# A change to a kernel

A Trainium2 kernel in raw Bass. Each change is traced through the code before it is run; then its result is given, and at the end why.

## The inputs

From the reference program:

~~~python
D_MODEL = 1024
BATCH = 1
SEQ = 256
DEPTH = 2
MIX_WIDTH = D_MODEL
A_HEADS = 8
A_HEAD_DIM = 64
IDX_HEADS = 8
IDX_DIM = 64
TOPK_MAX = 256
Q_BLOCK = 128
B_HEADS = 4
B_KEY_DIM = 64
B_VAL_DIM = 128
GATE_RANK = 16
GATE_TAU = 16.0
CHUNK = 64
D_FF = 2816
N_EXPERTS = 8
TOP_K_EXPERTS = 2
MOE_BLOCK = 256
N_DENSE = (DEPTH + 1) // 2
N_MOE = DEPTH // 2
DN_ALPHA = (2 * DEPTH) ** 0.25
DN_BETA = (8 * DEPTH) ** -0.25
NORM_EPS = 1e-5
A_Q_W = A_HEADS * A_HEAD_DIM
A_K_W = A_HEAD_DIM
A_V_W = A_HEAD_DIM
I_Q_W = IDX_HEADS * IDX_DIM
I_K_W = IDX_DIM
I_W_W = IDX_HEADS
B_Q_W = B_HEADS * B_KEY_DIM
B_K_W = B_HEADS * B_KEY_DIM
B_V_W = B_HEADS * B_VAL_DIM
B_G_W = B_HEADS * B_VAL_DIM
B_A_W = GATE_RANK
SEG_WIDTHS = (A_Q_W, A_K_W, A_V_W, I_Q_W, I_K_W, I_W_W, B_Q_W, B_K_W, B_V_W, B_G_W, B_A_W)
VALUE_SEGS = (2, 8)
PROJ_WIDTH = A_Q_W + A_K_W + A_V_W + I_Q_W + I_K_W + I_W_W + B_Q_W + B_K_W + B_V_W + B_G_W + B_A_W
kernel_name = 'hybrid_dsa_gla_deepnorm_moe'
def setup_inputs(seed: int = 0) -> dict:
    key = jax.random.key(seed)
    ks = jax.random.split(key, 20)
    f32 = jnp.float32
    nrm = lambda k, shape: jax.random.normal(k, shape, f32)
    col_scale = jnp.concatenate([
        jnp.full((w,), DN_BETA if i in VALUE_SEGS else 1.0, f32) for i, w in enumerate(SEG_WIDTHS)])
    return {
        'x': nrm(ks[0], (BATCH, SEQ, D_MODEL)),
        'c': nrm(ks[1], (BATCH, D_MODEL)),
        'w_in': nrm(ks[2], (DEPTH, D_MODEL, PROJ_WIDTH)) * (D_MODEL ** -0.5) * col_scale,
        'w_a2': nrm(ks[3], (DEPTH, GATE_RANK, B_HEADS * B_KEY_DIM)) * (GATE_RANK ** -0.5),
        'b_a': 0.1 * nrm(ks[4], (DEPTH, B_HEADS * B_KEY_DIM)),
        'gla_norm_g': 1.0 + 0.1 * nrm(ks[5], (DEPTH, B_VAL_DIM)),
        'w_out': nrm(ks[6], (DEPTH, MIX_WIDTH, D_MODEL)) * (MIX_WIDTH ** -0.5) * DN_BETA,
        'w_mod': nrm(ks[7], (DEPTH, D_MODEL, 6 * D_MODEL)) * (D_MODEL ** -0.5) * 0.1,
        'b_mod': 0.01 * nrm(ks[8], (DEPTH, 6 * D_MODEL)),
        'ln_g': 1.0 + 0.1 * nrm(ks[9], (DEPTH, 2, D_MODEL)),
        'ln_b': 0.02 * nrm(ks[10], (DEPTH, 2, D_MODEL)),
        'ffn_w_gate': nrm(ks[11], (N_DENSE, D_MODEL, D_FF)) * (D_MODEL ** -0.5),
        'ffn_w_up': nrm(ks[12], (N_DENSE, D_MODEL, D_FF)) * (D_MODEL ** -0.5),
        'ffn_w_down': nrm(ks[13], (N_DENSE, D_FF, D_MODEL)) * (D_FF ** -0.5) * DN_BETA,
        'w_router': nrm(ks[14], (N_MOE, D_MODEL, N_EXPERTS)) * (D_MODEL ** -0.5),
        'b_router': 0.01 * nrm(ks[15], (N_MOE, N_EXPERTS)),
        'moe_w_gate': nrm(ks[16], (N_MOE, N_EXPERTS, D_MODEL, D_FF)) * (D_MODEL ** -0.5),
        'moe_w_up': nrm(ks[17], (N_MOE, N_EXPERTS, D_MODEL, D_FF)) * (D_MODEL ** -0.5),
        'moe_w_down': nrm(ks[18], (N_MOE, N_EXPERTS, D_FF, D_MODEL)) * (D_FF ** -0.5) * DN_BETA,
    }
def setup_inputs(seed=0):
    import zlib
    import numpy as np
    out = dict(_drawn_inputs(seed))
    spreads = {}
    factors = {'b_a': 4.067, 'b_mod': 2.701, 'b_router': 21.744}
    for name, (base, spread) in spreads.items():
        noise = np.random.default_rng([zlib.crc32(name.encode()), seed]).standard_normal(out[name].shape)
        drawn = base * np.exp(spread * noise) if base else spread * noise
        out[name] = __import__('jax').numpy.asarray(drawn.astype(out[name].dtype))
    for name, factor in factors.items():
        out[name] = (out[name] * factor).astype(out[name].dtype)
    return out
~~~

## The kernel

This version passes the check below. Parts that the changes do not touch are left out, as marked.

~~~python
from contextlib import ExitStack
import concourse.bass as bass
from concourse import mybir
F32 = mybir.dt.float32
F32R = mybir.dt.float32r
I32 = mybir.dt.int32
ALU = mybir.AluOpType
ACT = mybir.ActivationFunctionType
AX = mybir.AxisListType
P = 128
D = 1024
KT = D // P
T = 256
TT = T // P
DEPTH = 2
# ... lines 16 to 28 left out
WMAX = 1024
NRAW = 14
# ... lines 31 to 34 left out
PER_EXPERT, FIRST = 35, 8
PER_PAIR = 2 * PER_EXPERT
# ... lines 37 to 50 left out
              (BV, 256), (BV + 256, 256), (BG, 256), (BG + 256, 256)]
NIN = len(W_IN_UNITS)
W_OUT_ORDER = (0, 2, 1, 3)
NU = NIN + len(W_OUT_ORDER)
# ... lines 55 to 61 stand in the diff
ROWS_DENSE, ROWS_MIX1 = 24, 64
ROWS_AT_STEP = (0, 5, 5, 5, 5, 4, 4, 4, 4, 4, 0)
MOD_AT_STEP = {3: 5, 5: 6, 6: 7, 8: 8}
FIRST_ROWS = [(1, k) for k in range(4)] + [(a, k + 4 * a) for k in range(4) for a in (1, 0)] + [(0, k) for k in range(4, 8)]
X_AFTER = (9, 11)
HF0, HF1, YC0, YC1, X0 = range(5)
NROWBUF = X0 + 8
# ... lines 69 to 75 stand in the diff
YT_BANK, YT_PAIR = (6, 7, 0, 3), (2, 3, 0, 1)
HEAD_GROUPS = [(0, range(p, 8, 2), 128) for p in range(2)] + [(1, range(g + p, g + p + 4, 2), 256) for g in (0, 4) for p in range(2)]
NG = len(HEAD_GROUPS)
def hybrid_decoder(nc, x, c, w_in, w_a2, b_a, gla_norm_g, w_out, w_mod, b_mod, ln_g, ln_b,
# ... lines 80 to 82 left out
    with ctx:
        top = [16640]
        def place(name, shape, dt=F32, at=None):
            size = 4
            for n in shape[1:]:
                size *= n
            size = (size + 31) // 32 * 32
            if at is None:
                at = top[0]
                top[0] += size
            return nc.alloc_sbuf_tensor_at(name, shape, dt, offset=at)
        def sem(name):
            return ctx.enter_context(nc.semaphore(name))
        x_sb = place("x_sb", [P, TT, D])
# ... lines 97 to 103 left out
        ycat = place("ycat", [P, TT, D])
        rows_at = top[0]
        g_row = place("g_row", [P, D])
        lng_row = place("lng_row", [P, D])
        lnb_row = place("lnb_row", [P, D])
        hidT_at = top[0]
# ... lines 110 to 127 left out
        modT = place("modT", [P, DEPTH * 48])
        ln_mod = place("ln_mod", [P, 3, 2, KT], at=stage_at)
        c_act = place("c_act", [P, KT])
# ... lines 131 to 151 left out
        over = top[0]
# ... lines 153 to 199 left out
        pT1 = place("pT1", [P, 16, P], at=hfull_at)
# ... lines 201 to 212 left out
        mod_first = place("mod_first", [P, KT, 2 * D], at=over)
        top[0] = spare_at
        mod_acc = [place(f"mod_acc{i}", [P, D]) for i in range(2)]
        assert top[0] <= 229344, top[0]
        mod_row = [[place(f"mod_row{l}_{i}", [P, D], at=at) for i, at in enumerate(
            [hfull_at, hfull_at + 4096, ycat_at, ycat_at + 4096] + [over + (32 if l else 48) * 1024 + 4096 * j for j in range(4 if l else 8)]
            + [over + 56 * 1024, over + 60 * 1024, over + 64 * 1024] * l)]
            for l in range(DEPTH)]
        u_at = [over - 48 * 1024, over - 40 * 1024, over - 8 * 1024, hidT_at]
        uh_at = [over - 32 * 1024, over - 24 * 1024, over - 16 * 1024]
        u_raw = [place(f"u_raw{i}", [P, KT, UNITC], at=at) for i, at in enumerate(u_at)]
        u_low = [place(f"u_low{i}", [P, KT, UNITC], F32R, at=at) for i, at in enumerate(u_at)]
        u_high = [place(f"u_high{i}", [P, KT, UNITC], F32R, at=at) for i, at in enumerate(uh_at)]
        raw_at = [over + 8192 * i for i in (0, 1, 2, 3, 6, 7, 8, 9, -6, -5, -4, -3, -2, -1)]
        assert over + 80 * 1024 <= end
        raw_w = [place(f"raw_w{i}", [P, 2, WMAX], at=raw_at[i]) for i in range(NRAW)]
        one_P = place("one_P", [P, TT, 2, SLOTS], F32R, at=over + 40 * 1024)
        heT = [place(f"heT{i}", [P, GROUPS, 8, 32], at=hidT_at + 3072 * i) for i in range(2)]
        he = place("he", [P, GROUPS, 256], at=hidT_at + 8192)
        xg = place("xg", [P, 2, KT, SLOTS], at=hTH_at)
        y_sum = place("y_sum", [P, D], at=hTL_at)
        last_G = place("last_G", [P, TT, GROUPS, P], at=hTL_at)
# ... lines 235 to 240 stand in the diff
        xL0 = place("xL0", [P, D], F32R, at=over + 36 * 1024)
        xL1 = place("xL1", [P, D], F32R, at=hfull_at + 4096)
        xH, xL = [xH0, xH1], [xL0, xL1]
        XB, XB_ORDER = ((4, 5), (6, 3)), ((0, 0), (1, 0), (1, 1), (0, 1))
        yH = place("yH", [P, D], F32R, at=hfull_at)
        yL = place("yL", [P, D], F32R, at=spare_at + 4096)
        gate3_row = mod_acc[0]
        bank = [ctx.enter_context(nc.psum_tensor(f"bank{i}", [P, 512], F32)) for i in range(8)]
        s = {}
        for name in """const c_ld x_ld stage_ld stage2_ld small_ld rows_ld wa2_ld pads stageT cols_rd cact mod_sum ik row_rd mod_ps modT x_ln xT_ps hfull hT_H hT_L
            brow_ld gn_ld wH wL proj evac idx_ps relu idxacc dve_chain act_chain pool_chain z_ps az decay
            qe ke kx_e kfac_rd gla_in hfull_a lnm wo at_ps at_sb at_msk o_ps ssq rms lg_ps lg_sb nmax pexp pt_ps pt_sb pv_ps ycat
# ... lines 253 to 265 stand in the diff
            return range(n, n + ROWS_AT_STEP[q])
        def row_landed(n):
            return 16 + 16 * sum(ROW_BUF[i] == ROW_BUF[n] for i in range(n + 1))
        def row_before(n):
# ... lines 270 to 291 left out
        def landed(first, g, ends):
            total = 0
            for i in range(first, g + 1, NRAW):
                n = i - FIRST
                q = n % PER_EXPERT
                down = DOWN_AT[0] <= q < GU_AT[2] or DOWN_AT[1] <= q < GU_AT[3] or q >= (DOWN_AT[2] if not ends or n < PER_EXPERT else GU_AT[3])
                total += 16 if n >= 0 and down else 32
            return total
        def slot_landed(pr, n, ends):
            g = FIRST + n
            return pr * landed(g, g + PER_PAIR - NRAW, False) + landed(g % NRAW, g, ends)
        @block.sync
        def _(sp):
            for i, (a, k) in enumerate(FIRST_ROWS):
                sp.dma_start(mod_first[:, k, a * D:(a + 1) * D], w_mod[0, k * P:(k + 1) * P, a * D:(a + 1) * D]).then_inc(mod_ld[i], 16)
# ... lines 307 to 311 left out
            def load_mod_rows(*rows):
                for n in rows:
                    m, l, a, k = MOD_ROWS[n]
                    mix = int(n >= ROWS_MIX1)
                    before = row_before(n)
                    if before is not None:
                        sp.wait_ge(s["row_rd"], before + 1)
                    if n == 0:
# ... lines 320 to 333 stand in the diff
                        sp.wait_ge(s["x_ln"], 2)
                    if n == ROWS_MIX1:
                        sp.wait_ge(s["x_ln"], 4)
                    sp.dma_start(mod_row[mix][ROW_BUF[n]][:], w_mod[l, k * P:(k + 1) * P, a * D:(a + 1) * D])\
                        .then_inc(row_ld[ROW_BUF[n]], 16)
            def unit_load(l, u):
                if u >= 4:
                    sp.wait_ge(s["proj"], l * NU + u - 3)
                elif l:
                    if u < 2:
                        sp.wait_ge(s["f_guL"], 2 * (STEPS - 2))
                    elif u == 2:
                        sp.wait_ge(s["f_gu"], 2 * (STEPS - 1))
                    else:
                        sp.wait_ge(s["f_d"], 4 * STEPS)
                for src, at in unit_parts(l, u):
# ... lines 350 to 356 stand in the diff
                    load_mod_rows(*rows_after_unit[l].get(u, ()))
            mixer_loads(0)
            def dense_gu(q):
                if q == 0:
                    sp.wait_ge(s["yT_L"], 4)
                elif q == 1:
                    sp.wait_ge(s["proj"], NU)
                elif q == 2:
                    sp.wait_ge(s["row_rd"], 22)
# ... lines 366 to 372 left out
            load_mod_rows(*range(14, ROWS_DENSE))
            dense_gu(0)
            dense_gu(1)
            for q in range(STEPS):
                if 1 <= q < STEPS - 1:
                    dense_gu(q + 1)
                if q >= 2:
                    sp.wait_ge(s["f_dL"], 2 * (q - 1))
                sp.dma_start(raw_d[q % 2][:], ffn_w_down[0, q * FC:(q + 1) * FC, :].rearrange("(k p) f -> p k f", p=P))\
# ... lines 382 to 390 stand in the diff
            def load_gate_up(e, pr, n, c):
                f = slice(CHUNK_AT[c], CHUNK_AT[c] + CHUNK_W[c])
                for k in range(KT):
                    i = (FIRST + n + k) % NRAW
                    slot_free(pr, n + k)
                    rows = slice(k * P, (k + 1) * P)
                    sp.dma_start(raw_w[i][:, 0, 0:CHUNK_W[c]], mg[e, rows, f]).then_inc(m_ld[i], 16)
                    sp.dma_start(raw_w[i][:, 1, 0:CHUNK_W[c]], mu[e, rows, f]).then_inc(m_ld[i], 16)
            def load_down(e, pr, n, c):
                for a in (1, 0, *range(2, TILES[c] // 2)):
                    i = (FIRST + n + a) % NRAW
                    if a:
                        slot_free(pr, n + a)
                    first = CHUNK_AT[c] + a * 256
                    sp.dma_start(raw_w[i][:].rearrange("p j d -> p (j d)"),
                                 md[e, first:first + 256, :].rearrange("(p j) d -> p (j d)", j=2)).then_inc(m_ld[i], 16)
            def expert_loads(e, pr, par, following):
                n = par * PER_EXPERT
                for cc in (1, 2, 3):
                    if cc < 3:
                        load_gate_up(e, pr, n + GU_AT[cc], cc)
                    elif following is not None:
# ... lines 413 to 417 left out
            load_gate_up(0, 0, -FIRST, 0)
# ... lines 419 to 424 left out
            n_last = sp.value_load(npass_i[0:1, 1:2], min_val=LAST1, max_val=LAST2)
            with sp.If(npass > 1):
                with sp.Fori(1, npass) as p:
                    pair_loads(last, p * (NE // 2) - 1, 0)
# ... lines 429 to 434 stand in the diff
            sp.wait_ge(s["stored"], 16 * TT)
        @block.gpsimd
        def _(pool):
            n = [0]
            def link(ins):
                n[0] += 1
                ins.then_inc(s["pool_chain"], 1)
                pool.wait_ge(s["pool_chain"], n[0])
# ... lines 443 to 464 left out
            pool.memset(tick[:, 0:1], 0.0).then_inc(s["m_used"], FREE)
# ... lines 466 to 468 left out
            def load_rows(ph):
                l, k = ph // 2, ph % 2
                pool.dma_start(lng_row[:], ln_g[l, k:k + 1, :].broadcast_to([P, D])).then_inc(s["rows_ld"], 16)
                pool.dma_start(lnb_row[:], ln_b[l, k:k + 1, :].broadcast_to([P, D])).then_inc(s["rows_ld"], 16)
            def norm_power(ph):
                for t in range(TT):
                    pool.wait_ge(s["mv"], ph * TT + t + 1)
                    link(pool.tensor_scalar(veps[:, t:t + 1], mv[:, t, 1:2], EPS, None, ALU.add))
                    rows = pool.tensor_tensor(rstd[:, t:t + 1], veps[:, t:t + 1], half_neg[:, 0:1], ALU.pow)
                    if ph < 3:
                        link(rows)
                        rows = pool.tensor_scalar(shift_n[:, t:t + 1], mv[:, t, 0:1], rstd[:, t:t + 1], -1.0, ALU.mult, ALU.mult)
                    rows.then_inc(s["rstd"], 1)
            def gate_bias(l, a, row):
                pool.dma_start(row[:], b_mod[l:l + 1, a * D:(a + 1) * D].broadcast_to([P, D])).then_inc(s["brow_ld"], 16)
# ... lines 484 to 507 left out
            pool.wait_ge(s["mod_ps"], 10)
# ... lines 509 to 512 left out
            pool.memset(ycat[:], 0.0).then_inc(s["m_acc"], 4)
            pool.wait_ge(s["m_end"], 1)
# ... lines 515 to 517 left out
        def _(act):
            A = nc.scalar.activation
            n = [0]
            def link(ins):
                n[0] += 1
                ins.then_inc(s["act_chain"], 1)
                act.wait_ge(s["act_chain"], n[0])
            act.wait_ge(s["c_ld"], 16)
            A(c_act[:], c_col[:], ACT.Silu).then_inc(s["cact"], 1)
# ... lines 527 to 614 left out
            def mixer(l):
# ... lines 616 to 662 left out
                act.wait_ge(s["row_rd"], 68 if l else 8)
# ... lines 664 to 723 left out
            def silu_chunk(pr, par, cc):
                E, w = pr * 2 + par, HALF[cc % 3]
                act.wait_ge(s["m_used"], pr * PER_PAIR + (FIRST + par * PER_EXPERT + GU_AT[cc] + KT if cc else KT) + FREE)
                if not isinstance(E, int) or E or cc:
                    act.wait_ge(s["m_tH"], E * 9 + 3 * cc)
                for g in range(GROUPS):
                    A(he[:, g, 0:w].rearrange("s (j b c) -> s j b c", b=2, c=32),
                      bank[g][:, 0:w].rearrange("s (j c b) -> s j b c", b=2, c=32), ACT.Silu).then_inc(s["m_silu"], 1)
# ... lines 732 to 735 left out
            def expert_rows(E, pr, n):
                act.wait_ge(s["m_used"], pr * PER_PAIR + FIRST + n + FREE)
                for g in range(GROUPS):
                    for h in range(2):
                        last = A(y_sum[32 * g:32 * g + 32, h * 512:h * 512 + 512], bank[3 + g][64 * h:64 * h + 32, :], ACT.Copy)
                    last.then_inc(s["m_y0"], 1)
                act.wait_ge(s["m_y1"], E + 1)
                for h in range(2):
                    cc = slice(h * 512, h * 512 + 512)
                    A(yH[0:SLOTS, cc], y_sum[0:SLOTS, cc], ACT.Copy).then_inc(s["m_yH"], 1)
            def slots_of_tokens(E):
                act.wait_ge(s["m_st"], E + 1)
                A(one_S[0:SLOTS, :], bank[7][0:SLOTS, 0:T], ACT.Copy).then_inc(s["m_S"], 1)
# ... lines 749 to 758 left out
            def act_expert(pr, par, final, ends):
                E = pr * 2 + par
                expert_rows(E, pr, par * PER_EXPERT)
                slots_of_tokens(E)
                silu_chunk(pr, par, 1)
                silu_chunk(pr, par, 2)
                if par and not final:
                    for r in range(4):
                        gathered(pr * 4 + 4, r)
                if not ends:
                    silu_chunk(pr, par, 3)
            act.wait_ge(s["npass"], 1)
            n_last = act.value_load(npass_i[0:1, 1:2], min_val=LAST1, max_val=LAST2)
            with act.Fori(0, n_last) as pr:
# ... lines 773 to 780 stand in the diff
            act.wait_ge(s["m_st"], n_last * 2 + 3)
            A(last_S[:, 0:2, :], bank[6][:].rearrange("p (g t) -> p g t", g=2), ACT.Copy)
            A(last_S[:, 2, :], bank[7][:, 0:T], ACT.Copy).then_inc(s["m_S"], 1)
        @block.tensor
        def _(pe):
            mm = nc.tensor.matmul
            def mm4(out_ap, lhsT, rhs, start, stop):
                for q in range(4):
                    p = slice(32 * q, 32 * q + 32)
                    last = mm(out_ap[p], lhsT[:, p], rhs, start=start, stop=stop)
# ... lines 791 to 812 left out
            def gate_sum(m, banks):
                for h, b in enumerate(banks):
                    last = mm(bank[b][:], ones[:, 0:P], mod_acc[m % 2][:, h * 512:(h + 1) * 512], start=True, stop=True)
                last.then_inc(s["mod_ps"], 1)
# ... lines 817 to 831 left out
            sum_chunk(ycat[:, 0, :], bank[6][:, 0:KT]).then_inc(s["mod_ps"], 1)
# ... lines 833 to 921 left out
            def mixer(l):
# ... lines 923 to 966 left out
                for h in range(B_HEADS):
                    e = slice(h * B_DV, (h + 1) * B_DV)
                    last = mm(bank[6][:, e], at_sb[:, 0, e], bv[:, 0, e], start=True, stop=True)
                last.then_inc(s["o_ps"], 1)
                for h in range(B_HEADS):
                    e = slice(h * B_DV, (h + 1) * B_DV)
                    mm(bank[7][:, e], at_sb[:, 1, e], bv[:, 1, e], start=True, stop=False)
                    last = mm(bank[7][:, e], at_sb[:, 2, e], bv[:, 0, e], start=False, stop=True)
# ... lines 975 to 978 left out
                last.then_inc(s["pv_ps"], 1)
# ... lines 980 to 995 left out
                last.then_inc(s["pv_ps"], 1)
# ... lines 997 to 1000 left out
                for part in (range(4, 8), range(0, 4)):
                    pe.wait_ge(s["yT_L"], 4 * l + (2 if part[0] else 4))
                    for i in range(2):
                        project_out(l, i, part)
                pe.wait_ge(s["row_rd"], 72 if l else 8)
                gate_sum(10 if l else 2, (1, 2))
                for t in range(TT):
                    for i in (2, 3):
                        project_out(l, i, range(4, 8), (t,))
                        project_out(l, i, range(0, 4), (t,))
                        if l == 0 and i == 2 + t:
# ... lines 1012 to 1020 stand in the diff
                return last
            def hidden_transposes(t, b):
                for j in range(2):
# ... lines 1024 to 1034 left out
            def gate_up_plain(t):
                for i, (k, raw) in enumerate((("g", raw_g), ("u", raw_u))):
                    pe.wait_ge(f_ld[k][1], 16)
                    for kt in KT_ORDER:
                        if i == 0:
                            token_tile(1, t, kt)
                        last = mm(bank[t][:, i * FC:(i + 1) * FC], hfull[:, kt, t * P:(t + 1) * P], raw[1][:, kt, :],
# ... lines 1042 to 1045 left out
            for q in range(STEPS):
# ... lines 1047 to 1070 left out
                if q < STEPS - 1:
                    pe.wait_ge(s["f_hid"], 2 * q + 1)
                    if q in MOD_AT_STEP:
                        m = MOD_AT_STEP[q]
                        pe.wait_ge(s["row_rd"], (m - 1) * KT)
                        pe.wait_ge(s["f_tL"], 2 * q)
                        sum_chunk(mod_acc[m % 2], bank[4][:, T:T + KT]).then_inc(s["mod_ps"], 1)
# ... lines 1078 to 1082 left out
            for t in range(2):
# ... lines 1084 to 1087 left out
                if t == 0:
# ... lines 1089 to 1091 left out
                    pe.wait_ge(s["row_rd"], ROWS_MIX1)
                    gate_sum(9, (0, 1))
                pe.wait_ge(s["f_tL"], 2 * q + 1 + t)
                for j in range(2):
                    pe.wait_ge(s["f_dL"], 2 * q + j + 1)
# ... lines 1097 to 1103 stand in the diff
                for k in range(4):
                    last = nc.tensor.transpose(bank[XB[t][h]][:, k * P:(k + 1) * P], hfull[:, 4 * h + k, t * P:(t + 1) * P], ident[:])
                last.then_inc(s["xb_ps"], 1)
# ... lines 1107 to 1126 left out
            def gather(r, b=6):
                for i in range(2):
                    kt = 2 * r + i
                    for j, part in enumerate((xH, xL)):
                        for t in range(TT):
                            last = mm(bank[b][:, i * 2 * SLOTS:(i + 1) * 2 * SLOTS], part[t][:, kt * P:(kt + 1) * P],
                                      one_P[:, t].rearrange("p i n -> p (i n)"), start=(j == 0 and t == 0), stop=(j == 1 and t == TT - 1))
                last.then_inc(s["xg_ps"], 1)
            def scatter(i, b):
                t, h = i // 2, i % 2
                tok, cc = slice(t * P, (t + 1) * P), slice(h * 512, (h + 1) * 512)
                mm(bank[b][:], one_S[0:SLOTS, tok], yH[0:SLOTS, cc], start=True, stop=False)
                mm(bank[b][:], one_S[0:SLOTS, tok], yL[0:SLOTS, cc], start=False, stop=True).then_inc(s["m_sc"], 1)
            def gate_up_tile(pr, n, k, c, i, ends=False):
                W = raw_w[(FIRST + n) % NRAW]
                pe.wait_ge(m_ld[(FIRST + n) % NRAW], slot_landed(pr, n, ends))
                cols = W[:, :, 0:CHUNK_W[c]].rearrange("k m (j r) -> k m j r", r=256)
                for g in range(GROUPS):
                    for q in range(4):
                        last = mm(bank[g][32 * q:32 * q + 32, 0:2 * HALF[c]].rearrange("s (m j r) -> s m j r", m=2, r=64),
                                  xg[:, i, k, 32 * g:32 * g + 32], cols[:, :, :, 64 * q:64 * q + 64], start=(k == 0), stop=(k == KT - 1))
                last.then_inc(s["m_used"], 1)
            def down_pairs(E, pr, par, n, c, pairing, ends):
                pe.wait_ge(s["m_tH"], E * 9 + 3 * c + 3)
                for a in range(TILES[c] // 2):
                    if pairing:
                        if a == 0:
                            pe.wait_ge(s["m_acc"], E * 4 + 8)
# ... lines 1155 to 1158 left out
                    W = raw_w[(FIRST + n + a) % NRAW]
                    pe.wait_ge(m_ld[(FIRST + n + a) % NRAW], slot_landed(pr, n + a, ends))
                    for g in range(GROUPS):
                        for q in range(4):
                            h, b = q // 2, q % 2
                            last = mm(bank[3 + g][32 * q:32 * q + 32, :], heT[(par + c) % 2][:, g, 2 * a + b, :], W[:, b, h * 512:(h + 1) * 512],
                                      start=(c == 0 and a == 0), stop=(c == 2 and a == TILES[c] // 2 - 1))
                    last.then_inc(s["m_used"], 1)
            def slot_transposes(E):
                pe.wait_ge(s["m_oS"], E + 1)
                for t in range(TT):
                    last = nc.tensor.transpose(bank[7][0:SLOTS, t * P:(t + 1) * P], one_G[:, t, :], ident[:])
                last.then_inc(s["m_st"], 1)
# ... lines 1172 to 1177 left out
            for k in range(KT):
                if k % 2 == 0:
                    pe.wait_ge(s["xg"], k // 2 + 1)
                gate_up_tile(0, k - FIRST, k, 0, 0)
            pe.wait_ge(s["npass"], 1)
            n_last = pe.value_load(npass_i[0:1, 1:2], min_val=LAST1, max_val=LAST2)
            def pe_expert(pr, par, final, ends):
                E = pr * 2 + par
                for cc in (1, 2, 3):
                    if cc < 3 or not ends:
                        if cc == 3 and par:
                            pe.wait_ge(s["xg"], pr * 4 + 8)
                        pe.wait_ge(s["m_hid"], E * 9 + 3 * cc)
                        for k in range(KT):
                            gate_up_tile(pr, par * PER_EXPERT + GU_AT[cc] + k, k, cc % 3, par if cc < 3 else 1 - par, ends)
                            if cc == 1 and k == 1:
                                pe.wait_ge(s["m_acc"], E * 4 + 4)
                                slot_transposes(E)
                            if cc == 1 and k == 4:
                                pe.wait_ge(s["m_S"], E + 1)
                                pe.wait_ge(s["m_yL"], E * 2 + 2)
                                scatter(0, 6)
                                scatter(1, 7)
                            if cc == 2 and k == 2:
                                pe.wait_ge(s["m_acc"], E * 4 + 6)
# ... lines 1203 to 1205 left out
                    if cc == 3 and ends:
                        pe.wait_ge(s["m_acc"], E * 4 + 8)
                        pe.wait_ge(s["m_oS"], E + 2)
                        for g in range(GROUPS):
# ... lines 1210 to 1215 stand in the diff
                pe_expert(pr, 1, False, False)
            pe_expert(n_last, 0, True, False)
            pe_expert(n_last, 1, True, True)
            n_done = n_last * 2 + 2
            pe.wait_ge(s["m_S"], n_done + 1)
            for t in range(TT):
                for g in range(GROUPS):
                    if t == 0:
                        pe.wait_ge(s["m_y1"], n_done + g + 1)
                    for h in range(2):
                        half = slice(64 * h, 64 * h + 64)
                        last = mm(bank[(6, 0)[t] + h][:], last_S[half, g, t * P:(t + 1) * P], y_last[half, g, :],
                                  start=(g == 0), stop=(g == GROUPS - 1))
                        if g == GROUPS - 1:
                            last.then_inc(s["m_sc"], 1)
        @block.vector
        def _(dve):
            V = nc.vector
            n = [0]
            def link(ins):
                n[0] += 1
                ins.then_inc(s["dve_chain"], 1)
                dve.wait_ge(s["dve_chain"], n[0])
            def conditioning(l, a, o):
                c0 = 48 * l + 8 * a
                return V.scalar_tensor_tensor(out=modT[:, c0:c0 + 8], in0=o, scalar=0.0 if a % 3 == 0 else 1.0,
                                              in1=cols[:, c0:c0 + 8], op0=ALU.add, op1=ALU.add)
            dve.wait_ge(s["cact"], 1)
            before = [0, 0]
            for i, (a, k) in enumerate(FIRST_ROWS):
                dve.wait_ge(mod_ld[i], 16)
                w, acc = mod_first[:, k, a * D:(a + 1) * D], ycat[:, a, :]
                if k == 0:
                    last = V.tensor_scalar(acc, w, c_act[:, 0:1], None, ALU.mult)
                else:
                    dve.wait_ge(s["dve_chain"], before[a])
                    last = V.scalar_tensor_tensor(out=acc, in0=w, scalar=c_act[:, k:k + 1], in1=acc,
                                                  op0=ALU.mult, op1=ALU.add)
# ... lines 1254 to 1263 left out
            dve.wait_ge(s["mod_ps"], 1)
            for a in range(2):
                last = conditioning(0, a, bank[6][:, a * KT:(a + 1) * KT])
            last.then_inc(s["modT"], 1)
            dve.wait_ge(s["modT"], 1)
            def gate_apply(m, banks, row):
                dve.wait_ge(s["mod_ps"], m)
                dve.wait_ge(s["brow_ld"], 16 * (GATES[m] + 1))
                for h, b in enumerate(banks):
                    cc = slice(h * 512, (h + 1) * 512)
                    last = V.scalar_tensor_tensor(out=row[:, cc], in0=bank[b][:], scalar=1.0, in1=row[:, cc],
                                                  op0=ALU.add, op1=ALU.add)
                last.then_inc(s["modT"], 1)
            def modulate_first():
                for kt in range(KT):
                    dve.wait_ge(s["xT_ps"], kt // 2 + 1)
                    V.tensor_scalar(hfull[:, kt, :], bank[kt // 2][:, (kt % 2) * T:(kt % 2 + 1) * T],
                                    modT[:, 8 + kt:9 + kt], modT[:, kt:kt + 1], ALU.mult, ALU.add).then_inc(s["hfull"], 1)
            def modulate(ph, t):
                dve.wait_ge(s["xT_ps"], 4 * ph + 2 * t + 2)
                b = bank[TOKEN_BANK[ph][t][0]]
                for kt in range(4):
                    V.tensor_scalar(hfull[:, kt, t * P:(t + 1) * P], b[:, kt * P:(kt + 1) * P], ln_mod[:, ph - 1, 0, kt:kt + 1],
                                    ln_mod[:, ph - 1, 1, kt:kt + 1], ALU.mult, ALU.add).then_inc(s["hfull"], 1)
            def norm_and_modulation(ph):
                base = 48 * ((ph + 1) // 2) + 24 * ((ph + 1) % 2)
                sc = modT[:, base + 8:base + 16]
                V.tensor_tensor(ln_mod[:, ph, 0, :], ln_cols[:, 8 * ph:8 * ph + 8], sc, ALU.mult)
                link(V.tensor_tensor(ln_mod[:, ph, 1, :], ln_cols[:, 32 + 8 * ph:40 + 8 * ph], sc, ALU.mult))
                V.tensor_tensor(ln_mod[:, ph, 1, :], ln_mod[:, ph, 1, :], modT[:, base:base + 8], ALU.add).then_inc(s["lnm"], 1)
# ... lines 1294 to 1300 left out
            def condition_rows(rows):
                for n in rows:
                    m, l, a, k = MOD_ROWS[n]
                    row, acc = mod_row[int(n >= ROWS_MIX1)][ROW_BUF[n]], mod_acc[m % 2][:]
                    dve.wait_ge(row_ld[ROW_BUF[n]], row_landed(n))
                    if n:
                        dve.wait_ge(s["row_rd"], n)
                    if k == 0:
                        if m >= 4:
                            dve.wait_ge(s["mod_ps"], m - 2)
                        last = V.tensor_scalar(acc, row[:], c_act[:, 0:1], None, ALU.mult)
                    else:
                        last = V.scalar_tensor_tensor(out=acc, in0=row[:], scalar=c_act[:, k:k + 1], in1=acc,
                                                      op0=ALU.mult, op1=ALU.add)
                    last.then_inc(s["row_rd"], 1)
# ... lines 1316 to 1322 left out
            def layer_norm(ph, terms):
                dve.wait_ge(s["modT"], (2, 9, 10)[ph])
# ... lines 1325 to 1327 left out
                for t in range(TT):
                    terms(t)
                    link(V.scalar_tensor_tensor(out=ycat[:, t, :], in0=x_sb[:, t, :], scalar=ALPHA, in1=ycat[:, t, :],
                                                op0=ALU.mult, op1=ALU.add))
                    for h in range(2):
                        last = V.bn_stats(stats[:, t, h, :], ycat[:, t, h * 512:(h + 1) * 512])
                    link(last)
                    V.bn_aggr(mv[:, t, :], stats[:, t]).then_inc(s["mv"], 1)
                    if ph == 0 and t == 0:
                        dve.wait_ge(s["mod_ps"], 4)
# ... lines 1338 to 1345 stand in the diff
                    low_of_tokens(ph + 1)
            def norm_out(ph):
                for t in range(TT):
                    dve.wait_ge(s["x_n"], TT * ph + t + 1)
                    link(V.tensor_tensor(x_sb[:, t, :], ycat[:, t, :], lng_row[:], ALU.mult))
                    V.tensor_tensor(x_sb[:, t, :], x_sb[:, t, :], lnb_row[:], ALU.add).then_inc(s["x_ln"], 1)
            def indexer(l):
                for k, (t, heads, keys) in enumerate(HEAD_GROUPS):
                    dve.wait_ge(s["relu"], l * NG + k + 1)
                    for i, h in enumerate(heads):
# ... lines 1356 to 1358 left out
                        else:
                            last = V.scalar_tensor_tensor(out=score[t][:], in0=src, scalar=iw[:, t, h:h + 1],
                                                          in1=score[t][:], op0=ALU.mult, op1=ALU.add)
# ... lines 1362 to 1365 left out
                for t in range(TT):
                    last = V.tensor_tensor(score[t][:], score[t][:], ahead[:, P:T] if t == 0 else ahead[:], ALU.add)
                link(last)
            def select(t, halfway=None):
# ... lines 1370 to 1375 left out
                link(V.tensor_tensor(dsel[t][:], score[t][:], dist[:, P:T] if t == 0 else dist[:], ALU.add))
            def decay(l):
                dve.wait_ge(s["z_ps"], l + 1)
                dve.wait_ge(s["az"], l + 1)
                for pr in range(2):
                    last = V.tensor_scalar(dec1[:, pr, :], bank[6][:, pr * T:(pr + 1) * T],
                                           cols[:, 104 + 2 * l + pr:105 + 2 * l + pr], 0.0, ALU.add, ALU.min)
# ... lines 1383 to 1385 left out
                for pr in range(2):
                    last = V.tensor_tensor_scan(bT[:, pr, :], ones[:], dec1[:, pr, :], 0.0, ALU.mult, ALU.add)
# ... lines 1388 to 1433 left out
            def attended(l, t, b):
                dve.wait_ge(s["pv_ps"], l * TT + t + 1)
# ... lines 1436 to 1446 left out
            def mixer(l):
# ... lines 1448 to 1458 left out
                else:
                    condition_rows(range(0, 2))
                low_unit(l, U_IQ1)
                if l == 0:
                    condition_rows(range(2, 4))
# ... lines 1464 to 1469 left out
                condition_rows(range(64, 66) if l else range(4, 6))
# ... lines 1471 to 1479 left out
                condition_rows(range(66, 69) if l else range(6, 9))
# ... lines 1481 to 1490 left out
                for i, b in enumerate(YT_BANK):
                    dve.wait_ge(s["yT_H"], 4 * l + i + 1)
                    k = slice(2 * YT_PAIR[i], 2 * YT_PAIR[i] + 2)
                    V.tensor_tensor(hT_L[:, k, :], bank[b][:].rearrange("p (a t) -> p a t", a=2),
                                    hT_H[:, k, :].bitcast(F32), ALU.subtract).then_inc(s["yT_L"], 1)
                    if i == 1:
# ... lines 1497 to 1507 stand in the diff
                    for h in range(2):
                        dve.wait_ge(s["proj" if t else "wo"], l * NU + NIN + 3 + h if t else 2 * l + 1 + h)
                        cc = slice(h * 512, (h + 1) * 512)
# ... lines 1511 to 1528 left out
            for q in range(STEPS):
# ... lines 1530 to 1548 left out
                condition_rows(step_rows(q))
                dve.wait_ge(s["f_tH"], 2 * q + 1)
                if q in MOD_AT_STEP:
                    conditioning(*MODS[MOD_AT_STEP[q] - FIRST_MOD], bank[4][:, T:T + KT]).then_inc(s["modT"], 1)
# ... lines 1553 to 1558 left out
            gate_apply(9, (0, 1), g_row)
# ... lines 1560 to 1587 left out
            V.tensor_tensor(sel[:], oh1[:], oh2[:], ALU.add).then_inc(s["sel"], 1)
# ... lines 1589 to 1618 left out
            link(V.tensor_scalar(npass_f[:, 1:2], npass_f[:, 0:1], float(SLOTS), 1.0, ALU.is_gt, ALU.add))
            for p in range(2, PASSES):
                link(V.tensor_scalar(npass_f[:, 2:3], npass_f[:, 0:1], float(p * SLOTS), None, ALU.is_gt))
                link(V.tensor_tensor(npass_f[:, 1:2], npass_f[:, 1:2], npass_f[:, 2:3], ALU.add))
            link(V.tensor_scalar(npass_f[:, 2:3], npass_f[:, 1:2], NE / 2.0, -1.0, ALU.mult, ALU.add))
            V.tensor_copy(npass_i[:], npass_f[:, 1:3]).then_inc(s["npass"], 1)
            dve.wait_ge(s["expd"], 1)
            link(V.tensor_scalar(v2[:, 4, :], v2[:, 3, :], 1.0, None, ALU.add))
# ... lines 1627 to 1631 left out
            for p in range(PASSES):
                last = V.tensor_tensor(gate_tab[:, :, 1 + p * NE:1 + (p + 1) * NE], gate[:], tmp[:], ALU.add)
            norm_out(2)
            def hidden_chunk(pr, par, cc):
                E, w = pr * 2 + par, HALF[cc % 3]
                def blocks(g):
                    dve.wait_ge(s["m_hid"], E * 9 + 3 * cc + (g + 1))
                    V.transpose(heT[(par + cc) % 2][:, g, 0:w // 32, :].rearrange("s n c -> s (n c)"), he[:, g, 0:w]).then_inc(s["m_tH"], 1)
                for g in range(GROUPS):
                    dve.wait_ge(s["m_silu"], E * 9 + 3 * cc + g + 1)
                    h = he[:, g, 0:w].rearrange("s (j b c) -> s j b c", b=2, c=32)
                    V.tensor_tensor(h, h, bank[g][:, w:2 * w].rearrange("s (j c b) -> s j b c", b=2, c=32), ALU.mult).then_inc(s["m_hid"], 1)
# ... lines 1644 to 1646 left out
            def expert_rows(E):
                for g in range(GROUPS):
                    dve.wait_ge(s["m_y0"], E * GROUPS + (g + 1))
                    for h in range(2):
                        a = y_sum[32 * g:32 * g + 32, h * 512:h * 512 + 512]
                        last = V.tensor_tensor(a, a, bank[3 + g][64 * h + 32:64 * h + 64, :], ALU.add)
                last.then_inc(s["m_y1"], 1)
                for h in range(2):
                    dve.wait_ge(s["m_yH"], E * 2 + (h + 1))
                    cc = slice(h * 512, (h + 1) * 512)
                    V.tensor_tensor(yL[0:SLOTS, cc], y_sum[0:SLOTS, cc], yH[0:SLOTS, cc].bitcast(F32), ALU.subtract)\
                        .then_inc(s["m_yL"], 1)
            def accumulate(E, quarters, banks):
                for i, b in zip(quarters, banks):
                    t, h = i // 2, i % 2
                    a = ycat[:, t, h * 512:(h + 1) * 512]
                    dve.wait_ge(s["m_sc"], E * 4 + (i + 1))
                    if i == 0:
                        dve.wait_ge(s["m_acc"], E * 4 + 4)
# ... lines 1666 to 1671 stand in the diff
                expert_rows(E)
                accumulate(E, (0, 1), (6, 7))
                hidden_chunk(pr, par, 1)
# ... lines 1675 to 1682 stand in the diff
            with dve.Fori(0, n_last) as pr:
                dve_expert(pr, 0, False, False)
                dve_expert(pr, 1, False, False)
            n_done = n_last * 2 + 2
            dve.wait_ge(s["xg"], n_done * 2)
            V.memset(tick[:, 6:7], 0.0).then_inc(s["m_end"], 1)
            dve_expert(n_last, 0, True, False)
            dve_expert(n_last, 1, True, True)
            for t in range(TT):
                last = V.tensor_scalar(last_G[:, t].rearrange("p g (q s) -> p g q s", q=4),
                                       slot_id[:, 0:SLOTS].rearrange("p (g s) -> p g s", g=GROUPS).unsqueeze(2).broadcast_to([P, GROUPS, 4, 32]),
# ... lines 1694 to 1699 stand in the diff
                                            op0=ALU.mult, op1=ALU.add))
            dve.wait_ge(s["g3"], 2)
            dve.wait_ge(s["m_used"], n_last * PER_PAIR + FIRST + PER_PAIR - KT + FREE)
            for g in range(GROUPS):
                V.tensor_tensor(y_last[:, g, :], bank[3 + g][:], gate3_half[:], ALU.mult).then_inc(s["m_y1"], 1)
            for t in range(TT):
                accumulate(n_done, (2 * t, 2 * t + 1), ((6, 7), (0, 1))[t])
                dve.wait_ge(s["m_acc"], n_done * 4 + 6 + 2 * t)
# ... lines 1708 to 1717 left out
            for t in range(TT):
                dve.wait_ge(s["rstd"], 3 * TT + t + 1)
                V.scalar_tensor_tensor(out=x_sb[:, t, :], in0=x_sb[:, t, :], scalar=rstd[:, t:t + 1], in1=lnb_row[:],
                                       op0=ALU.mult, op1=ALU.add).then_inc(s["x_ln"], 1)
_INS = ["x", "c", "w_in", "w_a2", "b_a", "gla_norm_g", "w_out", "w_mod", "b_mod", "ln_g", "ln_b",
        "ffn_w_gate", "ffn_w_up", "ffn_w_down", "w_router", "b_router", "moe_w_gate", "moe_w_up", "moe_w_down"]
_OUTS = [((1, T, D), "float32")]
# ... lines 1725 to 1739 left out
~~~

## The check

Each version is built for the chip and then run in the instruction-level simulator with its race detector on. The run must end, and the outputs must be finite and agree with the reference within bounds. A version can fail by a data race, a semaphore race, a deadlock, NaN or inf, wrong values, a read of memory that it has not written, or a refusal by the build. The simulator fills memory that was never written with NaN and refuses most reads of bytes that still belong to an earlier tile.

## Change 1, to the kernel above

~~~diff
--- before.py
+++ after.py
@@ -55,7 +55,7 @@
 PLAIN = 2
 NSPLIT = NU - PLAIN
 KW = 200
-MODS = [(0, 2), (0, 3), (0, 4), (1, 0), (1, 1), (1, 3), (1, 4), (0, 5), (1, 2), (1, 5)]
+MODS = [(0, 2), (0, 3), (0, 4), (1, 0), (1, 1), (1, 3), (1, 4), (0, 5), (1, 2)]
 FIRST_MOD = 2
 GATES = {2: 0, 9: 1, 10: 2, 11: 3}
 MOD_ROWS = [(m + FIRST_MOD, l, a, k) for m, (l, a) in enumerate(MODS) for k in range(KT)]
@@ -69,7 +69,7 @@
 HF, YC = [HF0, HF1], [YC0, YC1]
 ROW_BUF = (YC + YC + YC + HF + [YC0, X0 + 4, X0 + 2, X0 + 3] + HF + [X0 + i for i in range(8)] + HF
            + (HF + YC) * 10
-           + YC + HF + [YC0, X0 + 6, X0 + 4, X0 + 5] + HF + [X0 + i for i in range(4)] + HF)
+           + YC + HF + [YC0, X0 + 6, X0 + 4, X0 + 5])
 PT_BANK = (6, 7, 0, 1, 3, 0)
 TOKEN_BANK = {1: ((1, 2), (4, 5)), 2: ((0, 1), (2, 3)), 3: ((1, 2), (0, 3))}
 KT_ORDER = (4, 5, 6, 7, 0, 1, 2, 3)
@@ -235,6 +235,8 @@
         gate3_half = place("gate3_half", [P, 512], at=hTL_at + 4096)
         last_S = place("last_S", [P, GROUPS, T], at=hTH_at)
         y_last = place("y_last", [P, GROUPS, 512], at=hfull_at)
+        gate3_acc = place("gate3_acc", [P, D], at=over + 42 * 1024)
+        ones_late = place("ones_late", [P, P], at=hidT_at + 8192 + 3072)
         score, dsel, prob, relu = [score0, score1], [dsel0, dsel1], [prob0, prob1], [relu_a, relu_b]
         xH0 = place("xH0", [P, D], F32R, at=rows_at)
         xH1 = place("xH1", [P, D], F32R, at=over + 32 * 1024)
@@ -253,13 +255,14 @@
             yT_ps yT_H yT_L mv rstd x_n g3 stored
             f_guH f_guL f_gu f_silu f_hid f_t f_tH f_tL f_dH f_dL f_d
             rt_ps lg8 expd sel rank_ps npass lg_rd xb_ps xsplit xsplitL G xg_ps xg
-            m_used m_silu m_hid m_tH m_oS m_st m_S m_sc m_acc m_y0 m_y1 m_yH m_yL m_end""".split():
+            m_used m_silu m_hid m_tH m_oS m_st m_S m_sc m_acc m_y0 m_y1 m_yH m_yL m_end g_rows""".split():
             s[name] = sem("s_" + name)
         row_ld = [sem(f"s_row_ld{i}") for i in range(NROWBUF)]
         mod_ld = row_ld + [sem(f"s_mod_ld{i}") for i in range(NROWBUF, len(FIRST_ROWS))]
         w_ld = [sem(f"s_w_ld{i}") for i in range(4)]
         f_ld = {k: [sem(f"s_f_ld_{k}{i}") for i in range(3)] for k in "gud"}
         m_ld = [sem(f"s_m_ld{i}") for i in range(NRAW)]
+        g_ld = [sem(f"s_g_ld{i}") for i in range(4)]
         block = ctx.enter_context(nc.Block())
         def step_rows(q):
             n = ROWS_DENSE + sum(ROWS_AT_STEP[:q])
@@ -320,14 +323,12 @@
                         sp.wait_ge(s["mod_ps"], 1)
                     if n in (6, 66):
                         sp.wait_ge(s["proj"], mix * NU + U_KEYS + 1)
-                    if n in (12, 72):
-                        sp.wait_ge(s["pv_ps"], 2 * mix + 2)
+                    if n == 12:
+                        sp.wait_ge(s["pv_ps"], 2)
                     if n in (9, 69):
                         sp.wait_ge(s["at_ps"], 3 * mix + 3)
                     if n == 14:
                         sp.wait_ge(s["pv_ps"], 2)
-                    if n == 74:
-                        sp.wait_ge(s["yT_L"], 8)
                     if n == ROWS_DENSE:
                         sp.wait_ge(s["hT_L"], 4)
                         sp.wait_ge(s["f_gu"], 2)
@@ -350,7 +351,7 @@
                     sp.dma_start(u_raw[u % 4][:, :, at:at + src.shape[-1]], src.rearrange("(k p) f -> p k f", p=P))\
                         .then_inc(w_ld[u % 4], 16)
             rows_after_unit = ({3: (0, 1), 4: (2, 3), 5: (4, 5), 8: (6, 7), 9: (8, 9, 10, 11), 15: (12, 13)},
-                               {5: (64, 65), 8: (66, 67), 9: (68, 69, 70, 71), 15: (72, 73)})
+                               {5: (64, 65), 8: (66, 67), 9: (68, 69, 70, 71)})
             def mixer_loads(l):
                 for u in range(NU):
                     unit_load(l, u)
@@ -382,9 +383,8 @@
                     .then_inc(f_ld["d"][q % 2], 16)
                 load_mod_rows(*step_rows(q))
             mixer_loads(1)
-            load_mod_rows(*range(74, len(MOD_ROWS)))
             mg, mu, md = moe_w_gate[0], moe_w_up[0], moe_w_down[0]
-            sp.wait_ge(s["yT_L"], 8)
+            sp.wait_ge(s["row_rd"], len(MOD_ROWS))
             def slot_free(pr, n):
                 if not isinstance(pr, int) or pr or n >= NRAW - FIRST:
                     sp.wait_ge(s["m_used"], pr * PER_PAIR + FIRST + n - NRAW + 1 + FREE)
@@ -429,6 +429,11 @@
                     with sp.Fori(0, last) as pair:
                         pair_loads(pair, p * (NE // 2) + pair, pair * 2 + 2)
             pair_loads(last, n_last, None)
+            for i in range(4):
+                n = PER_PAIR - KT + i
+                slot_free(n_last, n)
+                sp.dma_start(raw_w[(FIRST + n) % NRAW][:], w_mod[1, 2 * i * P:2 * (i + 1) * P, 5 * D:6 * D].rearrange("(j p) d -> p j d", p=P))\
+                    .then_inc(g_ld[i], 16)
             for t in range(TT):
                 sp.wait_ge(s["x_ln"], 7 + t)
                 sp.dma_start(out[0, t * P:(t + 1) * P, :], x_sb[:, t, :]).then_inc(s["stored"], 16)
@@ -773,8 +778,8 @@
                 act_expert(pr, 0, False, False)
                 act_expert(pr, 1, False, False)
             act_expert(n_last, 0, True, False)
+            act_expert(n_last, 1, True, True)
             act.wait_ge(s["modT"], 11)
-            act_expert(n_last, 1, True, True)
             for h in range(2):
                 p = slice(64 * h, 64 * h + 64)
                 A(gate3_half[p, :], gate3_row[p, h * 512:(h + 1) * 512], ACT.Copy).then_inc(s["g3"], 1)
@@ -1012,9 +1017,6 @@
                             m = i + 1
                             pe.wait_ge(s["row_rd"], (m - 1) * KT)
                             sum_chunk(mod_acc[m % 2], bank[3 * t][:, 0:KT]).then_inc(s["mod_ps"], 1)
-                        elif l and t and i == 2:
-                            pe.wait_ge(s["row_rd"], len(MOD_ROWS))
-                            gate_sum(11, (0, 3))
             def gate_up(b, sH, sL, buf):
                 for kt in range(KT):
                     last = mm3(b[:], sH(kt), sL(kt), gu_H[buf][:, kt, :], gu_L[buf][:, kt, :], kt == 0, kt == KT - 1)
@@ -1097,7 +1099,6 @@
                     down(t, j, ybank[t], False, j == 1).then_inc(s["f_d"], 1)
             mixer(1)
             transposed_tile(3, 0)
-            pe.wait_ge(s["modT"], 11)
             transposed_tile(3, 1)
             def tokens_back(i):
                 t, h = XB_ORDER[i]
@@ -1210,6 +1211,11 @@
                             for t in range(TT):
                                 last = nc.tensor.transpose(bank[6 + g // 2][:, g % 2 * T + t * P:g % 2 * T + (t + 1) * P], last_G[:, t, g, :], ident[:])
                         last.then_inc(s["m_st"], 1)
+                        pe.wait_ge(s["m_hid"], E * 9 + 9)
+                        pe.wait_ge(s["g_rows"], 1)
+                        for h in range(2):
+                            last = mm(bank[h][:], ones_late[:], gate3_acc[:, h * 512:(h + 1) * 512], start=True, stop=True)
+                        last.then_inc(s["mod_ps"], 1)
                     down_pairs(E, pr, par, par * PER_EXPERT + DOWN_AT[cc - 1] - (KT if cc == 3 and ends else 0), cc - 1, pairing, ends)
             with nc.Fori(0, n_last, engines=[pe.engine], hint_back_edge=True) as pr:
                 pe_expert(pr, 0, False, False)
@@ -1338,8 +1344,6 @@
                         conditioning(0, 4, bank[3][:, 0:KT]).then_inc(s["modT"], 1)
                         dve.wait_ge(s["modT"], 4)
                         norm_and_modulation(0)
-                if ph == 2:
-                    gate_apply(11, (0, 3), gate3_row)
                 for t in range(TT):
                     modulate(ph + 1, t)
                 if ph < 2:
@@ -1497,11 +1501,12 @@
                         low_unit(l, NIN + 1)
                 condition_rows(range(69, 72) if l else range(9, 12))
                 low_unit(l, NIN + 2)
-                condition_rows(range(72, 76) if l else range(12, 16))
+                if l == 0:
+                    condition_rows(range(12, 16))
                 gate_apply(10 if l else 2, (1, 2), g_row)
                 low_unit(l, NIN + 3)
-                condition_rows(range(76, 80) if l else range(16, 24))
                 if l == 0:
+                    condition_rows(range(16, 24))
                     dve.wait_ge(s["mod_ps"], 3)
                     conditioning(0, 3, bank[0][:, 0:KT]).then_inc(s["modT"], 1)
                 def terms(t):
@@ -1666,6 +1671,19 @@
                     V.scalar_tensor_tensor(out=a, in0=bank[b][:], scalar=gate_tab[:, t, bass.ds(E, 1)],
                                            in1=a, op0=ALU.mult, op1=ALU.add).then_inc(s["m_acc"], 1)
             hidden_chunk(0, 0, 0)
+            def gate_rows(rows):
+                for k in rows:
+                    dve.wait_ge(g_ld[k // 2], 16)
+                    row = raw_w[(FIRST + PER_PAIR - KT + k // 2) % NRAW][:, k % 2, :]
+                    if k == 0:
+                        last = V.tensor_scalar(gate3_acc[:], row, c_act[:, 0:1], None, ALU.mult)
+                    else:
+                        last = V.scalar_tensor_tensor(out=gate3_acc[:], in0=row, scalar=c_act[:, k:k + 1], in1=gate3_acc[:],
+                                                      op0=ALU.mult, op1=ALU.add)
+                    if k < KT - 1:
+                        link(last)
+                    else:
+                        last.then_inc(s["g_rows"], 1)
             def dve_expert(pr, par, final, ends):
                 E = pr * 2 + par
                 one_hot(E, "m_oS")
@@ -1675,8 +1693,13 @@
                 accumulate(E, (2, 3), (6, 7))
                 if par and not final:
                     pair_one_hot(E + 2)
+                if ends:
+                    V.memset(ones_late[:], 1.0)
+                    gate_rows(range(0, 4))
                 hidden_chunk(pr, par, 2)
-                if not ends:
+                if ends:
+                    gate_rows(range(4, KT))
+                else:
                     hidden_chunk(pr, par, 3)
             dve.wait_ge(s["npass"], 1)
             n_last = dve.value_load(npass_i[0:1, 1:2], min_val=LAST1, max_val=LAST2)
@@ -1694,6 +1717,8 @@
                                        rank_tab[:, t, bass.ds(n_done, 1)], None, ALU.is_equal)
             last.then_inc(s["m_oS"], 1)
             dve.wait_ge(s["m_acc"], n_done * 4 + 4)
+            gate_apply(11, (0, 1), gate3_row)
+            dve.wait_ge(s["modT"], 11)
             for t in range(TT):
                 link(V.tensor_tensor(ycat[:, t, :], ycat[:, t, :], gate3_row[:], ALU.mult))
                 link(V.scalar_tensor_tensor(out=ycat[:, t, :], in0=x_sb[:, t, :], scalar=ALPHA, in1=ycat[:, t, :],
~~~

### Trace

1. Hunks in order.
- `MODS` loses (1, 5), so `MOD_ROWS` has 9*8 = 72 entries. `ROW_BUF` loses its last 8.
- New SBUF: `gate3_acc` at over+42K (4096 bytes) and `ones_late` at hidT_at+11264 (512 bytes).
- New semaphores: `g_rows` and `g_ld[0..3]`.
- SP: waits for n = 72 and 74 removed, rows 72 to 79 no longer loaded, and the `yT_L` 8 wait becomes `row_rd` 72. Four late loads go into `raw_w`.
- ACT: the `modT` 11 wait moves behind the last expert.
- PE: `gate_sum(11, (0, 3))` and the `modT` 11 wait before `transposed_tile(3, 1)` go. Two matmuls into banks 0 and 1 are added in the `ends` branch.
- DVE: `gate_apply(11, ...)` moves to the end with banks (0, 1), rows 72 to 79 go, and `gate_rows` is added.

2. Row tables. `ROW_BUF`: 6+2+4+2+8+2 = 24, then 40 gives 64, then 2+2+4 = 72. This equals `len(MOD_ROWS)`. Gate 10 is (1, 2), rows 64 to 71, and PE waits for `row_rd` 72, which DVE reaches with `condition_rows(range(69, 72)`. No printed wait needs more than 72.

3. Does `sp.wait_ge(s["row_rd"], len(MOD_ROWS))` cover what `yT_L` 8 covered? The DVE `yT_L` instructions are in the `YT_BANK` loop; `condition_rows(range(69, 72)...)` stands at the outer indentation after it. The Trainium skill states that the VectorE queue is strict FIFO, so row 71's increment comes after `yT_L` reached 8. The new wait must also protect rows 69 to 71, in buffers X0+6, X0+4, X0+5 with X0 = 4, thus indices 10, 8, 9: over+64K, 56K, 60K. `raw_w` slots 5 and 6 cover over+56K to 72K, and `row_rd` 72 says those rows are read. Closed.

4. Is bank 0 or 3 exposed when `transposed_tile(3, 1)` loses its wait? The removed wait guarded DVE's read in `gate_apply(11, (0, 3))`, which is gone from there. Earlier users are the yT transposes in banks 0 and 3 (`YT_BANK`). DVE's subtract reads the bank and ACT's `hT_H` before incrementing `yT_L`, and PE waits for `yT_L` up to 8 before its second half of `project_out`. Before the change `gate_sum` wrote banks 0 and 3 between the output projections, with the DVE read later still, so those projections do not hold live sums there. Closed by `pe.wait_ge(s["yT_L"], 4 * l + (2 if part[0] else 4))`.

5. Slots of the late loads. Each expert takes 24 gate/up tiles and 11 down tiles, 35. With chunks of 4, 4 and 3 pairs, `GU_AT[1..3]` would be 0, 12, 24 and `DOWN_AT` 8, 20, 32 (the constants are left out; the sum agrees with 35). The last expert starts at 35: GU2 tiles n = 47 to 54, down1 55 to 58, last down 59 to 61. `PER_PAIR - KT` = 62. The new n are 62 to 65, slots (8+62)%14 = 0, then 1, 2, 3. The last down tiles lie in slots 67 to 69 mod 14 = 11, 12, 13, so none is overwritten.
`slot_free(n_last, 62)` waits for 70*n_last + 57 + FREE, which is tile n = 48, the previous user of slot 0. The fourth load waits for tile 51 (slot 3). Reads precede the writes.

6. Shapes. The source is 256 rows by 1024 as "(j p) d -> p j d", giving [128, 2, 1024]; the destination is [P, 2, WMAX] with WMAX 1024. Row k = 2i + j is read as `raw_w[...][:, k % 2, :]` with `c_act[:, k:k + 1]` and `g_ld[k // 2]` at 16. One DMA uses each semaphore, so 16 means all landed. The (1, 5) column range is 5D to 6D. Correct.
Is `c_act` still alive? It is allocated ahead of the overlay. `raw_w` slots 8 to 13 take over-48K to over, the same bytes as `u_raw`/`u_high`, which are live while `condition_rows` reads `c_act`; so `c_act` is outside them. Overlays in left-out lines cannot be checked.

7. New buffers. `one_P` starts at over+40K. With `SLOTS` = 96 (three groups of 32) it takes 2*2*96*4 = 1536 bytes and ends at 41.5K. `xH1` and `xL0` fill 32K to 40K, and `raw_w` skips 32K to 48K. `gate3_acc` at 42K to 46K meets no printed late tensor. `he` is 3*256*4 = 3072 bytes at hidT_at+8192, and `ones_late` begins exactly at its end; `heT` ends at 6144. Left-out placements at either address are unknown.
`ones_late` is filled by `V.memset` and every element of `gate3_acc` is written at k = 0, before PE reads. The memset has no semaphore, but DVE is FIFO and the PE wait is on `g_rows`, incremented by k = 7 after linked instructions. Both matmul operands are F32 in SBUF, out [128, 512] in one bank each: legal.

8. DVE chain. `gate_rows` runs only with `ends`, outside the `Fori`, so the static counter `n[0]` still matches. k = 0 to 6 are linked, so each accumulator read sees its predecessor. k = 7 increments `g_rows`.

9. Can the last expert deadlock? DVE runs `accumulate(E, (2, 3))`, then waits for `g_ld[0]`, `g_ld[1]`, needing tiles 48 and 49, which are GU2 k = 1 and 2. PE enters GU2 after `m_hid` E*9+6, given by `hidden_chunk(.., 1)`, already done. Its k == 2 wait, `m_acc` E*4+6, comes from `accumulate(E, (0, 1))`, also done. PE therefore continues to tile 54 without the DVE row sums. SP's last down loads need only tiles up to 47. DVE then does chunk 2 and rows 4 to 7 (tiles 50, 51). It passes to `last_G` and `m_oS`. PE's `m_oS` E+2, `m_hid` E*9+9 and `g_rows` 1 all come from DVE instructions with no dependence on later PE work.
DVE then waits for `m_acc` n_done*4+4 = E*4+8, reached by quarters 2 and 3, then `mod_ps` 11, issued by PE right after `g_rows`. ACT's `modT` 11 wait follows its last expert, so silu of chunk 2 is not blocked. DVE later needs `g3` 2, which ACT gives without PE's remaining work. No cycle.

10. Banks 0 and 1. Before the new matmuls, ACT's silu and DVE's multiply have read them: `m_hid` E*9+9 is the third multiply, each after its `m_silu`. After them the readers are DVE `gate_apply`. The next PE writes to 0 and 1 are the t = 1 final sums, behind `m_y1` n_done+g+1, which DVE gives for `y_last` after `gate_apply`. In between PE writes banks 3 to 5 and, in the t = 0 final sums, 6 and 7. No conflict.

11. Bias and row. `gate_apply(11)` waits for `brow_ld` 64 = 16*(3+1); `gate3_row` is `mod_acc[0]`. Pool waits for `mod_ps` 10 near there; the bias line is left out. `yL` lies on `mod_acc[1]`, which no longer carries gate 11. The last sum in it is m = 9, whose PE reads finish before `gate_apply(9)`. DVE waits for `modT` 11 before using the row, and ACT for `gate3_half`.
One thing remains about left-out lines: another wait for `modT` or `mod_ps` 11 before the experts would hang. None is printed.

12. Weighing. No fault found. The riskiest access is the late write of `raw_w[0..3]` together with the reuse of bank 0 and 1; `slot_free(n_last, n)` and `pe.wait_ge(s["m_hid"], E * 9 + 9)` close them. The remaining doubt is unprinted overlays at the two new addresses. A pass is forecast.

Verdict before the run: it passes the check (chance of passing: 85 in 100).

### Result

The version passed the check. It also gave the right result on a Trainium2 chip.

## Why change 1 passed

A near version failed with a data race:

~~~text
RaceCondition: Single-core race (core 0)
WRITE(raw_w5_200) without proper synchronization with prior op READ(mod_row1_8_181) which is DVE instruction #503, but this WRITE is only synchronized with DVE instructions through #501. The current op is SDMA packets on HWDGE queue of SP (qSPDynamicHW) engines 0,1,2,3,4,5,6,7,8,9,10,11,12,13,14,15 (#170 on engine 0).
[cut]
~~~

From that version to this one:

~~~diff
--- before.py
+++ after.py
@@ -385,5 +385,5 @@
             mixer_loads(1)
             mg, mu, md = moe_w_gate[0], moe_w_up[0], moe_w_down[0]
-            sp.wait_ge(s["yT_L"], 8)
+            sp.wait_ge(s["row_rd"], len(MOD_ROWS))
             def slot_free(pr, n):
                 if not isinstance(pr, int) or pr or n >= NRAW - FIRST:
~~~

The easiest place to break was the hand-over from row buffers to expert weights on SP. Rows 69, 70 and 71 use `X0 + 6`, `X0 + 4`, `X0 + 5`, which are `mod_row[1]` entries 10, 8 and 9 at over+64K, 56K and 60K. `raw_w` slot 5 covers over+56K to 64K and slot 6 starts at over+64K. DVE reads those rows in `condition_rows(range(69, 72)...)`, after the loop that increments `yT_L`.

The near version kept `sp.wait_ge(s["yT_L"], 8)`. Its message names exactly this pair: `WRITE(raw_w5_200)` against `READ(mod_row1_8_181)`, DVE #503, ordered only through #501. Entry 8 holds row 70. The passing line `sp.wait_ge(s["row_rd"], len(MOD_ROWS))` waits for 72, so all three reads are complete. The rule comes from the message and the code: a DMA write over bytes that an engine reads must be issued behind a wait or an explicit drain that shows the last reader complete, here the wait for `row_rd` 72, which that reader increments.

Before the change the same `yT_L` wait sufficed because SP first ran `load_mod_rows(*range(74, len(MOD_ROWS)))`. Rows 78 and 79 reuse the buffers of rows 72 and 73, so `row_before` likely made SP wait for `row_rd` 73 and 74; its body is left out. Removing those rows removed that order.

The trace in hindsight. The forecast was right. Step 3 decided it: it placed the three last rows at over+56K to 68K, under `raw_w` slots 5 and 6, and closed the overlap with `row_rd` 72. The recount agrees, including tiles 48 to 51 freeing slots 0 to 3, `m_used` 70*n_last + 57 + FREE, and `m_acc` n_done*4+4 = E*4+8. Step 5 inferred `GU_AT` and `DOWN_AT` from a sum; steps 4, 6, 7 and 11 left bank order, overlays and other waits for 11 to unprinted lines. The simulator pass settles those doubts for the checker, and the separate chip run gave the right result. Step 12 ranked the late slot writes as riskiest, while the near run shows the step 3 wait was the tight one.

To carry over. When a change deletes the last loads of a reused buffer region, list the waits inside them and check that the next DMA into overlapping bytes is issued behind a wait or an explicit drain that shows the last remaining reader complete, not behind a wait for a value reached by an earlier instruction of the same engine.
